# A change to a kernel

A Trainium2 kernel in raw Bass. Each change is traced through the code before it is run; then its result is given, and at the end why.

## The inputs

From the reference program:

~~~python
D_MODEL = 1024
BATCH = 1
SEQ = 2048
DEPTH = 1
CHUNK = 64
N_MEM = 256
HEAD_DIM = 64
N_Q_HEADS = 8
N_KV_HEADS = 2
Q_PER_KV = N_Q_HEADS // N_KV_HEADS
WINDOW = 128
WINDOW_CHUNKS = WINDOW // CHUNK
ATTN_WIDTH = N_Q_HEADS * HEAD_DIM
KV_WIDTH = N_KV_HEADS * HEAD_DIM
POOL_WINDOWS = (2, 4, 8, 16)
POOL_GROUPS = len(POOL_WINDOWS)
POOL_WIDTH = D_MODEL // 2
POOL_GROUP_DIM = POOL_WIDTH // POOL_GROUPS
N_X_HEADS = 4
X_HEAD_DIM = D_MODEL // 8
X_WIDTH = N_X_HEADS * X_HEAD_DIM
N_BRANCHES = 3
IN_WIDTH = ATTN_WIDTH + 2 * KV_WIDTH + POOL_WIDTH + X_WIDTH
D_FF = 4 * D_MODEL
EPS = 1e-6
NEG_INF = -1e30
kernel_name = "gated_hybrid_window_pool_memory_block"
_drawn_inputs = setup_inputs
def setup_inputs(seed: int = 0) -> dict:
    key = jax.random.key(seed)
    ks = jax.random.split(key, 20)
    f32 = jnp.float32
    def nrm(k, shape, fan_in):
        return jax.random.normal(k, shape, f32) * (fan_in ** -0.5)
    def gain(k, shape):
        return 1.0 + 0.02 * jax.random.normal(k, shape, f32)
    return {
        "x": jax.random.normal(ks[0], (BATCH, SEQ, D_MODEL), f32),
        "mem": jax.random.normal(ks[1], (BATCH, N_MEM, D_MODEL), f32),
        "norm_mix_g": gain(ks[2], (DEPTH, D_MODEL)),
        "norm_mem_g": gain(ks[3], (DEPTH, D_MODEL)),
        "w_in": nrm(ks[4], (DEPTH, D_MODEL, IN_WIDTH), D_MODEL),
        "attn_sinks": 0.5 * jax.random.normal(ks[5], (DEPTH, N_Q_HEADS), f32),
        "w_pool": nrm(ks[6], (DEPTH, POOL_GROUPS, POOL_GROUP_DIM, POOL_GROUP_DIM), POOL_GROUP_DIM),
        "pool_scale": gain(ks[7], (DEPTH, POOL_WIDTH)),
        "w_mem_kv": nrm(ks[8], (DEPTH, D_MODEL, 2 * X_WIDTH), D_MODEL),
        "w_branch_attn": nrm(ks[9], (DEPTH, ATTN_WIDTH, D_MODEL), ATTN_WIDTH),
        "w_branch_pool": nrm(ks[10], (DEPTH, POOL_WIDTH, D_MODEL), POOL_WIDTH),
        "w_branch_mem": nrm(ks[11], (DEPTH, X_WIDTH, D_MODEL), X_WIDTH),
        "w_gate": nrm(ks[12], (DEPTH, D_MODEL, N_BRANCHES * D_MODEL), D_MODEL),
        "b_gate": 0.02 * jax.random.normal(ks[13], (DEPTH, N_BRANCHES * D_MODEL), f32),
        "w_out": nrm(ks[14], (DEPTH, D_MODEL, D_MODEL), D_MODEL),
        "norm_mlp_g": gain(ks[15], (DEPTH, D_MODEL)),
        "w_up": nrm(ks[16], (DEPTH, D_MODEL, D_FF), D_MODEL),
        "w_down": nrm(ks[17], (DEPTH, D_FF, D_MODEL), D_FF),
        "norm_final_g": gain(ks[18], (D_MODEL,)),
    }
def setup_inputs(seed=0):
    import zlib
    import numpy as np
    out = dict(_drawn_inputs(seed))
    spreads = {}
    factors = {'norm_mix_g': 5.168,
     'norm_mem_g': 8.0,
     'attn_sinks': 8.0,
     'pool_scale': 17.467,
     'b_gate': 8.0,
     'norm_mlp_g': 14.234,
     'norm_final_g': 8.449}
    for name, (base, spread) in spreads.items():
        noise = np.random.default_rng([zlib.crc32(name.encode()), seed]).standard_normal(out[name].shape)
        drawn = base * np.exp(spread * noise) if base else spread * noise
        out[name] = __import__('jax').numpy.asarray(drawn.astype(out[name].dtype))
    for name, factor in factors.items():
        out[name] = (out[name] * factor).astype(out[name].dtype)
    return out
~~~

## The kernel

This version passes the check below. Parts that the changes do not touch are left out, as marked.

~~~python
import concourse.bass as bass
from concourse import mybir
from concourse.alu_op_type import AluOpType as ALU
F32 = mybir.dt.float32
F32R = mybir.dt.float32r
ACT = mybir.ActivationFunctionType
AX_X = mybir.AxisListType.X
P = 128
D = 1024
KT = D // P
SEQ = 2048
TB = 512
NBLK = SEQ // TB
TT = TB // P
CHUNK = 64
HD = 64
NQ = 8
NKV = 2
WIN_KEYS = 3 * CHUNK
GROUPS = 4
POOL_WINDOWS = (2, 4, 8, 16)
PAD = 16
NXH = 4
NMEM = 256
MT = NMEM // P
DFF = 4 * D
EPS = 1e-6
FAR = 1e30
PC = 256
ATT_SCALE = HD ** -0.5
MEM_SCALE = P ** -0.5
SLOPES = [2.0 ** (-8.0 * (h + 1) / NQ) for h in range(NQ)]
W_KV, W_Q, W_U, W_X, W_POOL = 0, 1, 3, 5, 7
W_GATE0, W_MERGE, W_OUT, W_MLP = 8, 16, 32, 36
PIECES = 68
PIECES0 = 4
G_K, G_V, G_Q, G_VT, G_UX, G_POOL = 0, 1, 2, 6, 8, 16
G_GATE0, G_MERGE, G_OUT, G_MLP, G_NEXT, G_FIN = 20, 36, 68, 84, 148, 156
TILES = 164
G0_MEM, G0_X, G0_KV, TILES0 = 0, 4, 12, 20
ATT = 4
def build(nc, a, out):
    off = [16512]
    def at(name, shape, dt, offset):
        return nc.alloc_sbuf_tensor_at(name, shape, dt, offset=offset)
    def sb(name, shape, dt=F32):
        size = 4
        for s in shape[1:]:
            size *= s
        t = at(name, shape, dt, off[0])
        off[0] += (size + 31) // 32 * 32
        return t
    KB = 1024
# ... lines 54 to 91 left out
    k_pad = sb("k_pad", [P, CHUNK + TB])
    v_pad = sb("v_pad", [P, CHUNK + TB])
    v_tm = sb("v_tm", [P, TT + 1, P])
    dist0 = sb("dist0", [P, WIN_KEYS])
    dist = sb("dist", [P, WIN_KEYS])
# ... lines 97 to 99 left out
    par = sb("par", [P, 52])
# ... lines 101 to 111 left out
    inv_cnt = sb("inv_cnt", [P, GROUPS, PAD])
    pos = sb("pos", [P, PAD])
    head = sb("head", [P, GROUPS, PAD])
    m_half = sb("m_half", [P, 4])
    ssum = sb("ssum", [P, 4])
    svar = sb("svar", [P, 4])
    srs = sb("srs", [P, 4])
    fsum = sb("fsum", [P, TT, 2])
    fvar = sb("fvar", [P, 4])
    frs = sb("frs", [P, 4])
    assert off[0] <= 229344, off[0]
    PM_MIX, PM_MLP, PM_MEM, PM_BG, PM_PS = 0, 8, 16, 24, 48
    ps = nc.alloc_psum_tensor("ps", [P, 8, 512], F32)
    def sem(name):
        return nc.alloc_semaphore(name)
    const_ld = sem("const_ld")
    row_ld = sem("row_ld")
    mem_ld = sem("mem_ld")
    x_ld = sem("x_ld")
    xres_ld = [sem("xres_ld0"), sem("xres_ld1")]
    w_ld = [sem("w_ld0"), sem("w_ld1")]
    out_st = [sem("out_st0"), sem("out_st1")]
    hi_done = sem("hi_done")
    lo_done = sem("lo_done")
    tile_done = sem("tile_done")
    emptied = [sem(f"emptied{i}") for i in range(4)]
    att_done = sem("att_done")
    misc_done = sem("misc_done")
    setup = sem("setup")
# ... lines 141 to 143 left out
    sums = sem("sums")
# ... lines 145 to 153 left out
    y_done = sem("y_done")
# ... lines 155 to 158 left out
    sum_rdy = sem("sum_rdy")
# ... lines 160 to 171 left out
    u_sq = sem("u_sq")
    fsq = sem("fsq")
    fvar_rdy = sem("fvar_rdy")
    frms_rdy = sem("frms_rdy")
    def kp(w):
        return w.rearrange("(k p) n -> p k n", p=P)
# ... lines 178 to 186 left out
    def per_row(t, n, m):
        return t[:, 0:n].rearrange("p (h o) -> p h o", o=1).broadcast_to([P, n, m])
    def by_head(t, slot, tile, paired):
        if paired:
            return t[:, slot, :, tile * P:(tile + 1) * P].rearrange("p k (g c) -> p k g c", g=NKV)
        return t[:, slot, :, :].rearrange("p k (g c) -> p k g c", g=NKV)[:, :, :, tile * HD:(tile + 1) * HD]
    block = nc.Block()
    with block:
        @block.sync
        def _(sp):
# ... lines 197 to 202 left out
            sp.dma_start(g_fin[:], a["norm_final_g"].rearrange("(o n) -> o n", o=1).broadcast_to([P, D]))\
                .then_inc(const_ld, 16)
            def load(slot, src, value=None, kt=KT, dst=None):
                if value is not None:
                    sp.wait_ge(lo_done, value)
                half = kt // 2
                if dst is None:
                    dst = (stage[:, slot, 0:half, :], stage[:, slot, half:kt, :])
                    src = (src[:, 0:half, :], src[:, half:kt, :])
                for to, part in zip(dst, src):
                    sp.dma_start(to, part).then_inc(w_ld[slot], 16)
            for n in range(PIECES0):
                load(n % 2, w_mkv[:, :, n * PC:(n + 1) * PC], n - 1 if n >= 2 else None)
            def load_q(n, value):
                load((W_Q + n) % 2, [w_q[:, :, g, n * 128:(n + 1) * 128] for g in range(NKV)], value,
                     dst=[stage[:, (W_Q + n) % 2, :, g * 128:(g + 1) * 128] for g in range(NKV)])
            with sp.Fori(0, NBLK) as b:
# ... lines 220 to 240 left out
                for j in range(4):
                    load(j % 2, w_outv[:, :, j * PC:(j + 1) * PC], lo0 + (W_OUT + j))
                    sp.wait_ge(tile_done, t0 + (G_MERGE if j < 2 else G_OUT + 4 * (j - 2) + 2))
                    sp.wait_ge(x_ld, 16)
                    sp.dma_start(xres[:, j % 2], x_rows[:, bass.ds(row_q, TT), j * PC:(j + 1) * PC])\
                        .then_inc(xres_ld[j % 2], 16)
                sp.wait_ge(tile_done, t0 + G_OUT)
                sp.wait_ge(x_ld, 16)
                sp.dma_start(x_tm[:], x_rows[:, bass.ds(row_n, TT), :]).then_inc(x_ld, 16)
# ... lines 250 to 260 left out
            for s in range(2):
                sp.wait_ge(w_ld[s], 32 * ((PIECES0 + NBLK * PIECES) // 2 + 1))
        @block.scalar
        def _(act):
            def op(*args, **kw):
                return nc.scalar.activation(*args, **kw)
            def split(slot, loads, before, kt=KT, query=False):
                act.wait_ge(w_ld[slot], loads)
                if before is not None:
                    act.wait_ge(tile_done, before)
                if query:
                    for t in range(2):
                        last = op(by_head(w_hi, slot, t, True), by_head(stage, slot, t, False), ACT.Copy)
                    last.then_inc(hi_done, 1)
                    return
                op(w_hi[:, slot, 0:kt, :], stage[:, slot, 0:kt, :], ACT.Copy).then_inc(hi_done, 1)
            def row_sums(src, t, value):
                if value is not None:
                    act.wait_ge(sums, value)
                op(sq[:].rearrange("p a n -> p (a n)"), src[:, t, :], ACT.Square,
                   accum_out=ssum[:, t:t + 1]).then_inc(sums, 1)
            act.wait_ge(mem_ld, 16)
            for t in range(MT):
                row_sums(mem_tm, t, t if t else None)
            split(0, 32, None)
            act.wait_ge(par_rdy, 1)
            for k in range(KT):
                act.wait_ge(tile_done, G0_MEM + k // 2 + 1)
                op(m_hi[:, k, :], ring[:, k // 2, (k % 2) * NMEM:(k % 2 + 1) * NMEM], ACT.Copy,
                   scale=par[:, PM_MEM + k:PM_MEM + k + 1]).then_inc(half_hi, 1)
            act.wait_ge(x_ld, 16)
            act.wait_ge(var_rdy, 1)
            for t in range(TT):
                row_sums(x_tm, t, MT + t)
            split(1, 32, None)
            for k in range(KT):
                act.wait_ge(tile_done, G0_X + k + 1)
                op(h_hi[:, k, :], ring[:, k % 4, :], ACT.Copy,
                   scale=par[:, PM_MIX + k:PM_MIX + k + 1]).then_inc(half_hi, 1)
            for n in range(PIECES0):
                if n >= 1:
                    split((n + 1) % 2, 32 * ((n + 1) // 2 + 1), G0_KV + 2 * n)
                for z in range(2):
                    q = G0_KV + 2 * n + z
                    act.wait_ge(tile_done, q + 1)
                    dst = mem_k[:, 2 * n + z, :] if n < 2 else mem_v[:, z, (n - 2) * PC:(n - 1) * PC]
                    op(dst, ring[:, q % 4, 0:PC], ACT.Copy).then_inc(emptied[q % 4], 1)
            split(1, 32 * 3, TILES0, query=True)
            with act.Fori(0, NBLK) as b:
                t0 = act.snap(b * TILES + TILES0)
                e0 = act.snap(b * (TILES // 4) + TILES0 // 4)
                b8 = act.snap(b * 8)
                att0 = act.snap(b * 24)
                half0 = act.snap(b * 32)
                ld0 = act.snap(b * (32 * PIECES // 2) + 32 * (PIECES0 // 2 + 1))
                def hi(n, before, kt=KT, query=False):
                    split(n % 2, ld0 + 32 * (n // 2), t0 + before, kt, query)
                def copy(dst, q, src=None):
                    act.wait_ge(tile_done, t0 + (q + 1))
                    op(dst, ring[:, q % 4, :] if src is None else src, ACT.Copy).then_inc(emptied[q % 4], 1)
                op(k_pad[:, 0:CHUNK], k_pad[:, TB:TB + CHUNK], ACT.Copy)
                op(v_pad[:, 0:CHUNK], v_pad[:, TB:TB + CHUNK], ACT.Copy)
                op(u_pad[:, :, 0:PAD], u_pad[:, :, TB:TB + PAD], ACT.Copy).then_inc(tails, 1)
                act.wait_ge(tails, b + 1)
                copy(k_pad[:, CHUNK:], G_K)
# ... lines 326 to 333 left out
                for i in range(TT):
                    n = W_U + i
                    hi(n + 1, G_UX + 2 * i, kt=2 if n + 1 == W_POOL else KT)
                    act.wait_ge(nb_rdy, b8 + (i + 1))
                    for h in range(NQ):
                        op(scores[:, h, :], scores[:, h, :], ACT.Exp, scale=ATT_SCALE,
# ... lines 340 to 346 left out
                    for z in range(2):
                        last = op(pt_b[:, 4 * z:4 * z + 4, :].rearrange("p h n -> p (h n)"),
                                  ps[0:HD, ATT + 2 + z, :], ACT.Copy)
                    last.then_inc(pt_rdy, 1)
                    act.wait_ge(att_done, att0 + (3 * i + 3))
                    if i == 0:
                        for s in range(2):
                            act.wait_ge(out_st[s], half0)
                    op(y0_hi[:, :, i * P:(i + 1) * P], ps[:, ATT, :].rearrange("p (t n) -> p t n", n=P),
                       ACT.Copy).then_inc(y_hi_done, 1)
                hi(W_GATE0, G_POOL)
                act.wait_ge(pooled, b + 1)
                for g in range(GROUPS):
                    op(y1_hi[:, g, :], win_sum[:, g, PAD:], ACT.Copy).then_inc(pooled_hi, 1)
                for g in range(GROUPS):
                    act.wait_ge(tile_done, t0 + (G_POOL + g + 1))
                    op(y1_hi[:, g, :], ring[:, g, :], ACT.Copy,
                       scale=par[:, PM_PS + g:PM_PS + g + 1]).then_inc(half_hi, 1)
                for j in range(4):
                    hi(W_GATE0 + 2 * j + 1, G_GATE0 + 4 * j, kt=4)
                    act.wait_ge(nb_rdy, b8 + (j + 5))
                    for h in range(NXH):
                        last = op(m_scores[:, h, :], ps[:, ATT + h // 2, (h % 2) * NMEM:(h % 2 + 1) * NMEM],
                                  ACT.Exp, scale=MEM_SCALE, bias=nb[:, h:h + 1], accum_out=den[:, h:h + 1])
                    last.then_inc(ex_done, 1)
                    for z in range(2):
                        q = G_GATE0 + 4 * j + z
                        act.wait_ge(emptied[2 + z], e0 + q // 4)
                        act.wait_ge(tile_done, t0 + (q + 1))
                        op(temp[:, z, :], ring[:, z, :], ACT.Tanh, scale=0.5,
                           bias=half_bg[:, 2 * j + z:2 * j + z + 1]).then_inc(emptied[z], 1)
# ... lines 378 to 384 left out
                    op(y2_hi[:, :, j * P:(j + 1) * P], ps[:, ATT, :].rearrange("p (t n) -> p t n", n=P),
                       ACT.Copy).then_inc(y_hi_done, 1)
                for z in range(2):
                    act.wait_ge(emptied[2 + z], e0 + G_MERGE // 4)
                with act.Fori(0, 4) as j:
                    qj = act.snap(t0 + (j * 8 + G_MERGE))
                    ldj = act.snap(ld0 + (j * 64 + 32 * (W_MERGE // 2)))
                    sj = act.snap(b * 16 + j * 4)
                    for g in range(2):
                        split(1 - g, ldj + 32 * g, qj + 2 * g, kt=KT if g == 0 else 4)
                        for z in range(2):
                            if z == 0:
                                act.wait_ge(sum_rdy, sj)
                            act.wait_ge(tile_done, qj + (2 * g + z + 1))
                            op(temp[:, 2 * g + z, :], ring[:, 2 * g + z, :], ACT.Tanh, scale=0.5,
                               bias=half_bg[:, bass.ds(j * 2 + (8 * (g + 1) + z), 1)])\
                                .then_inc(emptied[2 * g + z], 1)
                    split(1, ldj + 32, qj + 4, kt=4)
                    split(0, ldj + 64, qj + 6)
                act.wait_ge(tile_done, t0 + (G_OUT - 4))
                for m in range(KT):
                    act.wait_ge(sum_rdy, b * 16 + (4 * (m // 2) + 3 + m % 2))
                    op(h_hi[:, m, :], resid[:, m, :], ACT.Copy, scale=0.5).then_inc(mrg_hi, 1)
                for j in range(4):
                    hi(W_OUT + 1 + j, G_OUT + 4 * j)
                    for z in range(2):
                        m = 2 * j + z
                        act.wait_ge(mrg_lo, b8 + (m + 1))
                        copy(resid[:, m, :], G_OUT + 4 * j + z)
                    for z in range(2):
                        m = 2 * j + z
                        act.wait_ge(emptied[2 + z], e0 + (G_OUT // 4 + j + 1))
                        if m >= 2:
                            act.wait_ge(sq_add, b8 + (m - 1))
                        op(sq[:, z, :], resid[:, m, :], ACT.Square).then_inc(sq_rdy, 1)
                for k in range(KT):
                    act.wait_ge(hm_full, b8 + (k + 1))
                    op(h_hi[:, k, :], temp[:, k % 4, :], ACT.Copy).then_inc(hm_hi, 1)
                act.wait_ge(x_ld, b * 16 + 32)
                for t in range(TT):
                    row_sums(x_tm, t, b * 4 + (MT + TT + t))
                with act.Fori(0, 4) as c:
                    qc = act.snap(t0 + (c * 16 + G_MLP))
                    ldc = act.snap(ld0 + (c * 128 + 32 * (W_MLP // 2)))
                    uc = act.snap(b * 32 + c * 8)
                    for i in range(4):
                        split(1 - i % 2, ldc + 32 * ((i + 1) // 2), qc + 2 * i)
                        for z in range(2):
                            t = 2 * i + z
                            act.wait_ge(u_sq, uc + t - 1 if t >= 2 else uc)
                            act.wait_ge(tile_done, qc + (t + 1))
                            op(temp[:, z, :], ring[:, t % 4, :], ACT.Relu).then_inc(relu_rdy, 1)
                            act.wait_ge(relu_rdy, uc + (t + 1))
                            op(u_hi[:, t, :], temp[:, z, :], ACT.Square).then_inc(u_hi_done, 1)
                    for i in range(4):
                        split(1 - i % 2, ldc + 32 * ((i + 5) // 2), qc + (8 + 2 * i))
                for k in range(KT):
                    act.wait_ge(tile_done, t0 + (G_NEXT + k + 1))
                    op(h_hi[:, k, :], ring[:, k % 4, :], ACT.Copy,
                       scale=par[:, PM_MIX + k:PM_MIX + k + 1]).then_inc(half_hi, 1)
                hi(PIECES + 1, G_NEXT, query=True)
                for t in range(TT):
                    for z in range(2):
                        q = G_FIN + 2 * t + z
                        act.wait_ge(fsq, b8 + (2 * t + z))
                        act.wait_ge(tile_done, t0 + (q + 1))
                        op(sq[:, z, :], ring[:, q % 4, :], ACT.Square, accum_out=fsum[:, t, z:z + 1]).then_inc(fsq, 1)
        @block.vector
        def _(dve):
            v = nc.vector
            def low(slot, value, kt=KT, query=False):
                dve.wait_ge(hi_done, value)
                if query:
                    for t in range(2):
                        last = v.tensor_tensor(by_head(w_lo, slot, t, True), by_head(stage, slot, t, False),
                                               by_head(w_hi, slot, t, True).bitcast(F32), ALU.subtract)
                    last.then_inc(lo_done, 1)
                    return
                v.tensor_tensor(w_lo[:, slot, 0:kt, :], stage[:, slot, 0:kt, :], w_hi[:, slot, 0:kt, :].bitcast(F32),
                                ALU.subtract).then_inc(lo_done, 1)
            dve.wait_ge(setup, 1)
            v.scalar_tensor_tensor(out=dist[:], in0=dist0[:], scalar=-1.0, in1=dist0[:], op0=ALU.mult, op1=ALU.max)\
                .then_inc(d, 1)
            for g, w in enumerate(POOL_WINDOWS):
                v.tensor_scalar(inv_cnt[:, g, :], pos[:], float(w), None, ALU.min).then_inc(d, 1)
            dve.wait_ge(d, 5)
            v.reciprocal(inv_cnt[:], inv_cnt[:])
            v.memset(dist[0:CHUNK, 2 * CHUNK:], FAR)
            v.memset(dist[CHUNK:P, 0:CHUNK], FAR).then_inc(d, 1)
            dve.wait_ge(d, 6)
            v.tensor_copy(dist0[:], dist[:]).then_inc(d, 1)
            dve.wait_ge(d, 7)
            v.memset(dist0[0:CHUNK, 0:CHUNK], FAR).then_inc(d, 1)
            dve.wait_ge(const_ld, 32)
            v.tensor_scalar(sink8[:], sink[:], 1.0 / ATT_SCALE, None, ALU.mult).then_inc(d, 1)
            v.tensor_scalar(g_fin[:], g_fin[:], float(D) ** 0.5, None, ALU.mult).then_inc(d, 1)
            dve.wait_ge(misc_done, 1)
            v.tensor_copy(par[:], ps[:, 6, 0:52]).then_inc(d, 1)
            dve.wait_ge(d, 11)
            v.tensor_scalar(half_bg[:], par[:, PM_BG:PM_BG + 24], 0.5, None, ALU.mult).then_inc(par_rdy, 1)
            def norm_rows(tm, nt, done, before):
                dve.wait_ge(sums, done)
                v.tensor_scalar(svar[:, 0:nt], ssum[:, 0:nt], D * EPS, None, ALU.add).then_inc(var_rdy, 1)
                dve.wait_ge(rms_rdy, before + 1)
                for t in range(nt):
                    last = v.tensor_scalar(tm[:, t, :], tm[:, t, :], srs[:, t:t + 1], float(D) ** 0.5,
                                           ALU.mult, ALU.mult)
                last.then_inc(xn_rdy, 1)
            def low_rows(k, src, g0, dst, hi_src, value, sem_):
                dve.wait_ge(half_hi, value)
                return v.scalar_tensor_tensor(out=dst, in0=src, scalar=par[:, g0 + k:g0 + k + 1],
                                              in1=hi_src.bitcast(F32), op0=ALU.mult, op1=ALU.subtract)\
                    .then_inc(sem_, 1)
# ... lines 498 to 509 left out
            D_BLK = 35
            with dve.Fori(0, NBLK) as b:
# ... lines 512 to 518 left out
                def chained(ins):
                    ins.then_inc(d, 1)
                    step[0] += 1
                    dve.wait_ge(d, dd + step[0])
                def lo(n, kt=KT, query=False):
                    low(n % 2, p0 + (n + 1), kt, query)
                lo(W_Q + 1, query=True)
                lo(W_U)
                for i in range(TT):
# ... lines 528 to 540 left out
                    if i == 0:
                        v.tensor_copy(dist0[:], dist[:]).then_inc(d, 1)
                        step[0] += 1
                    lo(n + 1, kt=2 if n + 1 == W_POOL else KT)
                    dve.wait_ge(ex_done, b8 + (i + 1))
                    chained(v.tensor_tensor(den2[:], den[:], es[:], ALU.add))
                    chained(v.reciprocal(rd[:], den2[:]))
# ... lines 548 to 568 left out
                for j in range(4):
                    dve.wait_ge(att_done, att0 + (3 * j + 13))
                    chained(v.tensor_reduce(mx[:, 0:NXH], ps[:, ATT:ATT + 2, :].rearrange("p a (h n) -> p (a h) n", h=2),
                                            AX_X, ALU.max))
                    v.tensor_scalar(nb[:, 0:NXH], mx[:, 0:NXH], -MEM_SCALE, None, ALU.mult).then_inc(nb_rdy, 1)
                    lo(W_GATE0 + 2 * j + 1, kt=4)
                    dve.wait_ge(ex_done, b8 + (j + 5))
                    chained(v.reciprocal(rd[:, 0:NXH], den[:, 0:NXH]))
                    v.tensor_tensor(m_scores[:], m_scores[:], per_row(rd, NXH, NMEM), ALU.mult).then_inc(p_rdy, 1)
                    lo(W_GATE0 + 2 * j + 2)
                    for z in range(2):
                        q = G_GATE0 + 4 * j + 2 + z
                        dve.wait_ge(emptied[z], e0 + (q // 4 + 1))
                        dve.wait_ge(tile_done, t0 + (q + 1))
                        v.scalar_tensor_tensor(out=resid[:, 2 * j + z, :], in0=temp[:, z, :], scalar=1.0,
                                               in1=ring[:, 2 + z, :], op0=ALU.add, op1=ALU.mult)\
                            .then_inc(emptied[2 + z], 1)
                    dve.wait_ge(y_hi_done, b8 + (j + 5))
                    v.tensor_tensor(y2_lo[:, :, j * P:(j + 1) * P], ps[:, ATT, :].rearrange("p (t n) -> p t n", n=P),
                                    y2_hi[:, :, j * P:(j + 1) * P].bitcast(F32), ALU.subtract).then_inc(y_done, 1)
                with dve.Fori(0, 4) as j:
                    qj = dve.snap(t0 + (j * 8 + G_MERGE))
# ... lines 591 to 604 left out
                for m in range(KT):
                    dve.wait_ge(mrg_hi, b8 + (m + 1))
                    v.scalar_tensor_tensor(out=h_lo[:, m, :], in0=resid[:, m, :], scalar=0.5,
                                           in1=h_hi[:, m, :].bitcast(F32), op0=ALU.mult, op1=ALU.subtract)\
                        .then_inc(mrg_lo, 1)
                for j in range(4):
                    lo(W_OUT + 1 + j)
                    for z in range(2):
                        m = 2 * j + z
                        q = G_OUT + 4 * j + 2 + z
                        dve.wait_ge(emptied[z], e0 + (q // 4 + 1))
                        dve.wait_ge(tile_done, t0 + (q + 1))
                        v.tensor_tensor(resid[:, m, :], resid[:, m, :], ring[:, 2 + z, :], ALU.add)\
                            .then_inc(emptied[2 + z], 1)
                dve.wait_ge(misc_done, b * 2 + 2)
                v.tensor_scalar(fvar[:], ps[:, ATT, 0:TT], D * EPS, None, ALU.add).then_inc(nvar_rdy, 1)
                dve.wait_ge(nrms_rdy, b + 1)
                for t in range(TT):
# ... lines 623 to 626 left out
                for k in range(KT + 2):
                    if k >= 2:
                        dve.wait_ge(hm_hi, b8 + (k - 1))
                        v.tensor_tensor(h_lo[:, k - 2, :], temp[:, (k - 2) % 4, :], h_hi[:, k - 2, :].bitcast(F32),
                                        ALU.subtract).then_inc(hm_lo, 1)
                    if k < KT:
                        if k >= 4:
                            dve.wait_ge(hm_lo, b8 + (k - 3))
                        v.scalar_tensor_tensor(out=temp[:, k % 4, :], in0=resid[:, k, :],
                                               scalar=par[:, PM_MLP + k:PM_MLP + k + 1], in1=ps[:, ATT + 1, :],
                                               op0=ALU.mult, op1=ALU.mult).then_inc(hm_full, 1)
                norm_rows(x_tm, TT, b * 4 + (MT + 2 * TT), b + 2)
                with dve.Fori(0, 4) as c:
# ... lines 640 to 642 left out
                    for i in range(4):
                        low(1 - i % 2, pc + (i + 2))
                        for z in range(2):
                            t = 2 * i + z
                            dve.wait_ge(relu_rdy, uc + (t + 1))
                            v.tensor_tensor(temp[:, 2 + z, :], temp[:, z, :], temp[:, z, :], ALU.mult).then_inc(u_sq, 1)
                            dve.wait_ge(u_sq, uc + (t + 1))
                            dve.wait_ge(u_hi_done, uc + (t + 1))
                            v.tensor_tensor(u_lo[:, t, :], temp[:, 2 + z, :], u_hi[:, t, :].bitcast(F32),
                                            ALU.subtract).then_inc(emptied[t % 4], 1)
                    for i in range(4):
                        low(1 - i % 2, pc + (i + 6))
                        for z in range(2):
# ... lines 656 to 658 left out
                                            ALU.add).then_inc(emptied[t % 4], 1)
                for k in range(KT):
                    low_rows(k, ring[:, k % 4, :], PM_MIX, h_lo[:, k, :], h_hi[:, k, :],
                             b * 12 + (2 * KT + 4 + k + 1), emptied[k % 4])
                lo(PIECES + 1, query=True)
                for t in range(TT):
                    dve.wait_ge(fsq, b8 + (2 * t + 2))
                    v.tensor_scalar(fvar[:, t:t + 1], fsum[:, t, 0:1], fsum[:, t, 1:2], D * EPS, ALU.add, ALU.add)\
                        .then_inc(fvar_rdy, 1)
                    dve.wait_ge(frms_rdy, b * 4 + (t + 1))
                    dve.wait_ge(out_st[t % 2], b * 32 + 16 * (t // 2))
                    for z in range(2):
                        q = G_FIN + 2 * t + z
                        v.scalar_tensor_tensor(out=out_tm[:, t % 2, z * 512:(z + 1) * 512], in0=ring[:, q % 4, :],
                                               scalar=frs[:, t:t + 1], in1=g_fin[:, z * 512:(z + 1) * 512],
                                               op0=ALU.mult, op1=ALU.mult).then_inc(emptied[q % 4], 1)
                assert step[0] == D_BLK, step[0]
        @block.gpsimd
        def _(pool):
            g_ = nc.gpsimd
            g_.memset(ident[:], 0.0).then_inc(win, 1)
            g_.memset(ones[:], 1.0)
            g_.memset(m_half[:], -0.5)
            g_.memset(k_pad[:, TB:], 0.0)
            g_.memset(v_pad[:, TB:], 0.0)
            g_.memset(u_pad[:, :, TB:], 0.0)
            g_.iota(dist0[:], [[-1, WIN_KEYS]], base=CHUNK, channel_multiplier=1,
                    allow_small_or_imprecise_dtypes=True)
            g_.iota(pos[:], [[1, PAD]], base=1, channel_multiplier=0, allow_small_or_imprecise_dtypes=True)
            pool.wait_ge(win, 1)
            g_.affine_select(out=ident[:], in_=ident[:], compare_op=ALU.not_equal, fill=1.0, base=0,
                             pattern=[[-1, P]], channel_multiplier=1).then_inc(setup, 1)
            def power(dst, src, n, wait_sem, value, done):
                pool.wait_ge(wait_sem, value)
                g_.tensor_tensor(dst, src, m_half[:, 0:n], ALU.pow).then_inc(done, 1)
            power(srs[:, 0:MT], svar[:, 0:MT], MT, var_rdy, 1, rms_rdy)
            power(srs[:], svar[:], TT, var_rdy, 2, rms_rdy)
            with pool.Fori(0, NBLK) as b:
# ... lines 697 to 701 left out
                for z in range(4):
                    pool.wait_ge(emptied[z], e0 + (G_UX // 4 + 1))
                steps = 0
                for g in range(GROUPS):
                    src = u_pad[:, g, :]
                    for s in range(g + 1):
                        dst = win_sum[:, g, :] if (g - s) % 2 == 0 else win_tmp[:]
                        sh, first = 2 ** s, 2 ** (s + 1) - 1
                        if steps:
                            pool.wait_ge(win, w0 + steps)
                        g_.tensor_tensor(dst[:, first:], src[:, first:], src[:, first - sh:PAD + TB - sh], ALU.add)\
                            .then_inc(win, 1)
                        steps += 1
                        src = dst
                for j in range(4):
                    ej = e0 + (j * 2 + G_MERGE // 4)
                    sj = b16 + j * 4
                    for g in range(2):
                        for z in range(2):
                            if g:
                                pool.wait_ge(sum_rdy, sj + (z + 1))
                            else:
                                pool.wait_ge(emptied[2 + z], e0 + G_MERGE // 4)
                            pool.wait_ge(emptied[2 * g + z], ej + 2)
                            dst = resid[:, 2 * j + z, :]
                            g_.tensor_tensor(dst, dst, temp[:, 2 * g + z, :], ALU.add).then_inc(sum_rdy, 1)
                for m in range(KT):
                    pool.wait_ge(sq_rdy, b8 + (m + 1))
                    if m == 1:
                        g_.tensor_tensor(sq_sum[:], sq[:, 0, :], sq[:, 1, :], ALU.add).then_inc(sq_add, 2)
                    elif m > 1:
                        pool.wait_ge(sq_add, b8 + m)
                        g_.tensor_tensor(sq_sum[:], sq_sum[:], sq[:, m % 2, :], ALU.add).then_inc(sq_add, 1)
                power(frs[:], fvar[:], TT, nvar_rdy, b + 1, nrms_rdy)
                power(srs[:], svar[:], TT, var_rdy, b + 3, rms_rdy)
                for t in range(TT):
                    power(frs[:, t:t + 1], fvar[:, t:t + 1], 1, fvar_rdy, b * 4 + (t + 1), frms_rdy)
                    for z in range(2):
                        q = G_FIN + 2 * t + z
                        pool.wait_ge(emptied[q % 4], e0 + (q // 4 + 1))
                    pool.dma_start(out_rows[:, bass.ds(b * TT + t, 1), :].rearrange("p t n -> p (t n)"), out_tm[:, t % 2, :])\
                        .then_inc(out_st[t % 2], 16)
            for s in range(2):
                pool.wait_ge(out_st[s], 32 * NBLK)
        @block.tensor
        def _(pe):
            mm = nc.tensor.matmul
            def product(dst, wh, wl, xh, xl, first, last):
                mm(dst, wh, xh, start=first, stop=False)
                mm(dst, wh, xl, start=False, stop=False)
                return mm(dst, wl, xh, start=False, stop=last)
            def transpose(dst, src, n=P):
                return nc.tensor.transpose(dst, src, ident[0:n, 0:n])
# ... lines 755 to 781 left out
                        if n < 2:
                            last = product(ring[:, q % 4, 0:PC], wh[:, c], wl[:, c], xh, xl, k == 0, k == KT - 1)
                        else:
                            last = product(ring[:, q % 4, 0:PC], xh[:, c], xl[:, c], wh, wl, k == 0, k == KT - 1)
                    last.then_inc(tile_done, 1)
            with pe.Fori(0, NBLK) as b:
                t0 = None
                e0 = pe.snap(b * (TILES // 4) + TILES0 // 4)
                b8 = pe.snap(b * 8)
                p0 = pe.snap(b * PIECES + PIECES0)
                def gemm(slot, z, bank, xh, xl, kt=KT, ready=None):
                    for k in range(kt):
                        if ready is not None:
                            ready(k)
                        wh, wl = w_hi[:, slot, k, z * P:(z + 1) * P], w_lo[:, slot, k, z * P:(z + 1) * P]
                        last = product(ring[:, bank, :], wh, wl, xh[:, k, :], xl[:, k, :], k == 0, k == kt - 1)
                    last.then_inc(tile_done, 1)
                def piece(n, q0, xh, xl, kt=KT, ready=None):
                    pe.wait_ge(lo_done, p0 + (n + 1))
                    for z in range(2):
                        q = q0 + z
                        pe.wait_ge(emptied[q % 4], e0 + q // 4)
                        gemm(n % 2, z, q % 4, xh, xl, kt, ready if z == 0 else None)
                piece(W_KV, G_K, h_hi, h_lo, ready=lambda k: pe.wait_ge(emptied[k % 4], e0 + k // 4 - 3))
                for n in range(2):
                    piece(W_Q + n, G_Q + 2 * n, h_hi, h_lo)
# ... lines 808 to 812 left out
                last.then_inc(tile_done, 1)
                transpose(ring[0:CHUNK, G_VT % 4 + 1, 0:P], v_pad[:, TB:TB + CHUNK]).then_inc(tile_done, 1)
                for i in range(TT):
                    if i == 0:
                        for q in range(G_Q, G_Q + 4):
                            pe.wait_ge(emptied[q % 4], e0 + (q // 4 + 1))
                    pe.wait_ge(y_done, b8 + i)
                    for h in range(NQ):
                        g, t = h // 4, h % 4
                        last = mm(ps[:, ATT + h // 2, (h % 2) * WIN_KEYS:(h % 2 + 1) * WIN_KEYS],
                                  q_att[g * HD:(g + 1) * HD, t, i * P:(i + 1) * P],
                                  k_pad[g * HD:(g + 1) * HD, i * P:i * P + WIN_KEYS], start=True, stop=True)
                    last.then_inc(att_done, 1)
                    piece(W_U + i, G_UX + 2 * i, h_hi, h_lo)
                    pe.wait_ge(p_rdy, b8 + (i + 1))
                    for h in range(NQ):
                        transpose(ps[:, ATT + h // 4, (h % 4) * P:(h % 4 + 1) * P], scores[:, h, 0:P])
                    for h in range(NQ):
                        last = transpose(ps[0:HD, ATT + 2 + h // 4, (h % 4) * P:(h % 4 + 1) * P], scores[:, h, P:])
                    last.then_inc(att_done, 1)
                    pe.wait_ge(pt_rdy, b8 + (i + 1))
                    if i == 0:
                        for z in range(2):
# ... lines 836 to 841 left out
                    last.then_inc(att_done, 1)
                pe.wait_ge(lo_done, p0 + (W_POOL + 1))
                for g in range(GROUPS):
                    pe.wait_ge(pooled_lo, b * 4 + (g + 1))
                    pe.wait_ge(emptied[g], e0 + G_POOL // 4)
                    c = slice((g % 2) * P, (g % 2 + 1) * P)
                    product(ring[:, g, :], w_hi[:, 1, g // 2, c], w_lo[:, 1, g // 2, c],
                            y1_hi[:, g, :], y1_lo[:, g, :], True, True).then_inc(tile_done, 1)
                for j in range(4):
                    n, q = W_GATE0 + 2 * j, G_GATE0 + 4 * j
                    pe.wait_ge(y_done, b8 + (j + 4))
                    for h in range(NXH):
                        if j == 0:
                            pe.wait_ge(emptied[h], e0 + ((G_UX + 4) // 4 + 1))
                        last = mm(ps[:, ATT + h // 2, (h % 2) * NMEM:(h % 2 + 1) * NMEM],
                                  q_mem[:, h, j * P:(j + 1) * P], mem_k[:, h, :], start=True, stop=True)
                    last.then_inc(att_done, 1)
                    piece(n, q, h_hi, h_lo)
                    pe.wait_ge(p_rdy, b8 + (j + 5))
                    for h in range(NXH):
                        for t in range(MT):
# ... lines 863 to 866 left out
                    piece(n + 1, q + 2, y0_hi, y0_lo, kt=4)
                    pe.wait_ge(pt_rdy, b8 + (j + 5))
                    for h in range(NXH):
                        for t in range(MT):
# ... lines 871 to 873 left out
                with pe.Fori(0, 4) as j:
                    ej = pe.snap(e0 + (j * 2 + G_MERGE // 4))
                    pj = pe.snap(p0 + (j * 4 + W_MERGE))
                    for r, (xh, xl, kt) in enumerate(((h_hi, h_lo, KT), (h_hi, h_lo, KT),
                                                      (y1_hi, y1_lo, 4), (y2_hi, y2_lo, 4))):
                        pe.wait_ge(lo_done, pj + (r + 1))
                        if r == 3:
                            pe.wait_ge(y_done, b8 + 8)
                        for z in range(2):
                            bank = (2 * r + z) % 4
                            pe.wait_ge(emptied[bank], ej + r // 2)
                            gemm(r % 2, z, bank, xh, xl, kt)
                for j in range(4):
                    pe.wait_ge(xres_ld[j % 2], b * 32 + (16 * (j // 2) + 16))
# ... lines 888 to 893 left out
                    piece(W_OUT + j, G_OUT + 4 * j + 2, h_hi, h_lo,
                          ready=(lambda k: pe.wait_ge(mrg_lo, b8 + (k + 1))) if j == 0 else None)
                pe.wait_ge(sq_add, b8 + 8)
                for t in range(TT):
                    last = mm(ps[:, ATT, t:t + 1], sq_sum[:, t * P:(t + 1) * P], ones[:, 0:1], start=True, stop=True)
# ... lines 899 to 901 left out
                with pe.Fori(0, 4) as c:
                    ec = pe.snap(e0 + (c * 4 + G_MLP // 4))
                    pc = pe.snap(p0 + (c * 8 + W_MLP))
                    for half, (xh, xl) in enumerate(((h_hi, h_lo), (u_hi, u_lo))):
                        for i in range(4):
                            pe.wait_ge(lo_done, pc + (4 * half + i + 1))
                            for z in range(2):
# ... lines 909 to 911 left out
                                if i == 0 and z == 0:
                                    ready = (lambda k: pe.wait_ge(hm_lo, b8 + (k + 1))) if half == 0 else \
                                        (lambda k: pe.wait_ge(emptied[k % 4], ec + (k // 4 + 1)))
                                gemm(i % 2, z, t % 4, xh, xl, KT, ready)
# ... lines 916 to 930 left out
_INS = ["x", "mem", "norm_mix_g", "norm_mem_g", "w_in", "attn_sinks", "w_pool", "pool_scale", "w_mem_kv",
        "w_branch_attn", "w_branch_pool", "w_branch_mem", "w_gate", "b_gate", "w_out", "norm_mlp_g", "w_up",
        "w_down", "norm_final_g"]
def kernel(**inputs):
# ... lines 935 to 939 left out
    for name in _INS:
        arrays[f"in_{name}"] = np.ascontiguousarray(inputs[name])
        aps[name] = nc.dram_tensor(f"in_{name}", arrays[f"in_{name}"].shape, F32, kind="ExternalInput").ap()
    out = nc.dram_tensor("out", (1, SEQ, D), F32, kind="ExternalOutput").ap()
# ... lines 944 to 947 left out
~~~

## The check

Each version is built for the chip and then run in the instruction-level simulator with its race detector on. The run must end, and the outputs must be finite and agree with the reference within bounds. A version can fail by a data race, a semaphore race, a deadlock, NaN or inf, wrong values, a read of memory that it has not written, or a refusal by the build. The simulator fills memory that was never written with NaN and refuses most reads of bytes that still belong to an earlier tile.

## Change 1, to the kernel above

~~~diff
--- before.py
+++ after.py
@@ -30,7 +30,7 @@
 ATT_SCALE = HD ** -0.5
 MEM_SCALE = P ** -0.5
 SLOPES = [2.0 ** (-8.0 * (h + 1) / NQ) for h in range(NQ)]
-W_KV, W_Q, W_U, W_X, W_POOL = 0, 1, 3, 5, 7
+W_KV, W_Q, W_U, W_POOL = 0, 1, 3, 7
 W_GATE0, W_MERGE, W_OUT, W_MLP = 8, 16, 32, 36
 PIECES = 68
 PIECES0 = 4
@@ -283,6 +283,7 @@
             for t in range(MT):
                 row_sums(mem_tm, t, t if t else None)
             split(0, 32, None)
+            op(fsum[:, :, 0], ssum[:, 0:TT], ACT.Copy).then_inc(fsq, 1)
             act.wait_ge(par_rdy, 1)
             for k in range(KT):
                 act.wait_ge(tile_done, G0_MEM + k // 2 + 1)
@@ -351,7 +352,7 @@
                     act.wait_ge(att_done, att0 + (3 * i + 3))
                     if i == 0:
                         for s in range(2):
-                            act.wait_ge(out_st[s], half0)
+                            act.wait_ge(out_st[s], half0 + 1)
                     op(y0_hi[:, :, i * P:(i + 1) * P], ps[:, ATT, :].rearrange("p (t n) -> p t n", n=P),
                        ACT.Copy).then_inc(y_hi_done, 1)
                 hi(W_GATE0, G_POOL)
@@ -394,7 +395,7 @@
                         split(1 - g, ldj + 32 * g, qj + 2 * g, kt=KT if g == 0 else 4)
                         for z in range(2):
                             if z == 0:
-                                act.wait_ge(sum_rdy, sj)
+                                act.wait_ge(sum_rdy, sj + 1)
                             act.wait_ge(tile_done, qj + (2 * g + z + 1))
                             op(temp[:, 2 * g + z, :], ring[:, 2 * g + z, :], ACT.Tanh, scale=0.5,
                                bias=half_bg[:, bass.ds(j * 2 + (8 * (g + 1) + z), 1)])\
@@ -403,7 +404,7 @@
                     split(0, ldj + 64, qj + 6)
                 act.wait_ge(tile_done, t0 + (G_OUT - 4))
                 for m in range(KT):
-                    act.wait_ge(sum_rdy, b * 16 + (4 * (m // 2) + 3 + m % 2))
+                    act.wait_ge(sum_rdy, b * 16 + (4 * (m // 2) + 4 + m % 2))
                     op(h_hi[:, m, :], resid[:, m, :], ACT.Copy, scale=0.5).then_inc(mrg_hi, 1)
                 for j in range(4):
                     hi(W_OUT + 1 + j, G_OUT + 4 * j)
@@ -431,7 +432,7 @@
                         split(1 - i % 2, ldc + 32 * ((i + 1) // 2), qc + 2 * i)
                         for z in range(2):
                             t = 2 * i + z
-                            act.wait_ge(u_sq, uc + t - 1 if t >= 2 else uc)
+                            act.wait_ge(u_sq, uc + (t if t >= 2 else 1))
                             act.wait_ge(tile_done, qc + (t + 1))
                             op(temp[:, z, :], ring[:, t % 4, :], ACT.Relu).then_inc(relu_rdy, 1)
                             act.wait_ge(relu_rdy, uc + (t + 1))
@@ -446,7 +447,7 @@
                 for t in range(TT):
                     for z in range(2):
                         q = G_FIN + 2 * t + z
-                        act.wait_ge(fsq, b8 + (2 * t + z))
+                        act.wait_ge(fsq, b8 + (2 * t + z + 1))
                         act.wait_ge(tile_done, t0 + (q + 1))
                         op(sq[:, z, :], ring[:, q % 4, :], ACT.Square, accum_out=fsum[:, t, z:z + 1]).then_inc(fsq, 1)
         @block.vector
@@ -468,8 +469,8 @@
             for g, w in enumerate(POOL_WINDOWS):
                 v.tensor_scalar(inv_cnt[:, g, :], pos[:], float(w), None, ALU.min).then_inc(d, 1)
             dve.wait_ge(d, 5)
-            v.reciprocal(inv_cnt[:], inv_cnt[:])
-            v.memset(dist[0:CHUNK, 2 * CHUNK:], FAR)
+            v.reciprocal(inv_cnt[:], inv_cnt[:]).then_inc(u_sq, 1)
+            v.memset(dist[0:CHUNK, 2 * CHUNK:], FAR).then_inc(y_done, 1)
             v.memset(dist[CHUNK:P, 0:CHUNK], FAR).then_inc(d, 1)
             dve.wait_ge(d, 6)
             v.tensor_copy(dist0[:], dist[:]).then_inc(d, 1)
@@ -646,7 +647,7 @@
                             t = 2 * i + z
                             dve.wait_ge(relu_rdy, uc + (t + 1))
                             v.tensor_tensor(temp[:, 2 + z, :], temp[:, z, :], temp[:, z, :], ALU.mult).then_inc(u_sq, 1)
-                            dve.wait_ge(u_sq, uc + (t + 1))
+                            dve.wait_ge(u_sq, uc + (t + 2))
                             dve.wait_ge(u_hi_done, uc + (t + 1))
                             v.tensor_tensor(u_lo[:, t, :], temp[:, 2 + z, :], u_hi[:, t, :].bitcast(F32),
                                             ALU.subtract).then_inc(emptied[t % 4], 1)
@@ -662,11 +663,11 @@
                              b * 12 + (2 * KT + 4 + k + 1), emptied[k % 4])
                 lo(PIECES + 1, query=True)
                 for t in range(TT):
-                    dve.wait_ge(fsq, b8 + (2 * t + 2))
+                    dve.wait_ge(fsq, b8 + (2 * t + 3))
                     v.tensor_scalar(fvar[:, t:t + 1], fsum[:, t, 0:1], fsum[:, t, 1:2], D * EPS, ALU.add, ALU.add)\
                         .then_inc(fvar_rdy, 1)
                     dve.wait_ge(frms_rdy, b * 4 + (t + 1))
-                    dve.wait_ge(out_st[t % 2], b * 32 + 16 * (t // 2))
+                    dve.wait_ge(out_st[t % 2], b * 32 + (16 * (t // 2) + 1))
                     for z in range(2):
                         q = G_FIN + 2 * t + z
                         v.scalar_tensor_tensor(out=out_tm[:, t % 2, z * 512:(z + 1) * 512], in0=ring[:, q % 4, :],
@@ -678,9 +679,9 @@
             g_ = nc.gpsimd
             g_.memset(ident[:], 0.0).then_inc(win, 1)
             g_.memset(ones[:], 1.0)
-            g_.memset(m_half[:], -0.5)
-            g_.memset(k_pad[:, TB:], 0.0)
-            g_.memset(v_pad[:, TB:], 0.0)
+            g_.memset(m_half[:], -0.5).then_inc(sum_rdy, 1)
+            g_.memset(k_pad[:, TB:], 0.0).then_inc(out_st[0], 1)
+            g_.memset(v_pad[:, TB:], 0.0).then_inc(out_st[1], 1)
             g_.memset(u_pad[:, :, TB:], 0.0)
             g_.iota(dist0[:], [[-1, WIN_KEYS]], base=CHUNK, channel_multiplier=1,
                     allow_small_or_imprecise_dtypes=True)
@@ -719,7 +720,7 @@
                     for g in range(2):
                         for z in range(2):
                             if g:
-                                pool.wait_ge(sum_rdy, sj + (z + 1))
+                                pool.wait_ge(sum_rdy, sj + (z + 2))
                             else:
                                 pool.wait_ge(emptied[2 + z], e0 + G_MERGE // 4)
                             pool.wait_ge(emptied[2 * g + z], ej + 2)
@@ -742,7 +743,7 @@
                     pool.dma_start(out_rows[:, bass.ds(b * TT + t, 1), :].rearrange("p t n -> p (t n)"), out_tm[:, t % 2, :])\
                         .then_inc(out_st[t % 2], 16)
             for s in range(2):
-                pool.wait_ge(out_st[s], 32 * NBLK)
+                pool.wait_ge(out_st[s], 32 * NBLK + 1)
         @block.tensor
         def _(pe):
             mm = nc.tensor.matmul
@@ -785,7 +786,6 @@
                             last = product(ring[:, q % 4, 0:PC], xh[:, c], xl[:, c], wh, wl, k == 0, k == KT - 1)
                     last.then_inc(tile_done, 1)
             with pe.Fori(0, NBLK) as b:
-                t0 = None
                 e0 = pe.snap(b * (TILES // 4) + TILES0 // 4)
                 b8 = pe.snap(b * 8)
                 p0 = pe.snap(b * PIECES + PIECES0)
@@ -816,7 +816,7 @@
                     if i == 0:
                         for q in range(G_Q, G_Q + 4):
                             pe.wait_ge(emptied[q % 4], e0 + (q // 4 + 1))
-                    pe.wait_ge(y_done, b8 + i)
+                    pe.wait_ge(y_done, b8 + (i + 1))
                     for h in range(NQ):
                         g, t = h // 4, h % 4
                         last = mm(ps[:, ATT + h // 2, (h % 2) * WIN_KEYS:(h % 2 + 1) * WIN_KEYS],
@@ -849,7 +849,7 @@
                             y1_hi[:, g, :], y1_lo[:, g, :], True, True).then_inc(tile_done, 1)
                 for j in range(4):
                     n, q = W_GATE0 + 2 * j, G_GATE0 + 4 * j
-                    pe.wait_ge(y_done, b8 + (j + 4))
+                    pe.wait_ge(y_done, b8 + (j + 5))
                     for h in range(NXH):
                         if j == 0:
                             pe.wait_ge(emptied[h], e0 + ((G_UX + 4) // 4 + 1))
@@ -878,7 +878,7 @@
                                                       (y1_hi, y1_lo, 4), (y2_hi, y2_lo, 4))):
                         pe.wait_ge(lo_done, pj + (r + 1))
                         if r == 3:
-                            pe.wait_ge(y_done, b8 + 8)
+                            pe.wait_ge(y_done, b8 + 9)
                         for z in range(2):
                             bank = (2 * r + z) % 4
                             pe.wait_ge(emptied[bank], ej + r // 2)
~~~

### Trace

1. The hunks, in the order of the diff:
 - Constants: `W_X` goes, and `W_POOL` stays 7.
 - Scalar prologue: a new Copy reads `ssum[:, 0:TT]`, writes `fsum[:, :, 0]` and adds 1 to `fsq`.
 - Scalar: the `out_st` wait before `y0_hi` rises by 1.
 - Scalar: two `sum_rdy` waits rise by 1.
 - Scalar: the `u_sq` wait is rewritten, and the `fsq` wait rises by 1.
 - Vector prologue: the reciprocal adds 1 to `u_sq`, and the `dist` memset adds 1 to `y_done`.
 - Vector: the waits on `u_sq`, `fsq` and `out_st` rise by 1.
 - Pool prologue: the memset of `m_half` adds 1 to `sum_rdy`; those of `k_pad` and `v_pad` add 1 to `out_st[0]` and `out_st[1]`.
 - Pool: the `sum_rdy` wait and the final `out_st` wait rise by 1.
 - Tensor: `t0 = None` goes, and three `y_done` waits rise by 1.

2. Names. Do any printed lines still use `W_X`? The printed pieces use `W_KV`, `W_Q`, `W_U`, `W_POOL` and later constants, and no printed line names `W_X`. The loads in lines 220 to 240 are left out, so a use there cannot be settled. The tensor block's `t0` was None, so no arithmetic could rest on it.

3. `u_sq`. The reciprocal lifts it to 1 before any loop.
 - For c = 0 in block 0, uc = 0. At t = 0 and t = 1 Scalar waits for 1, which the prologue gives.
 - At t = 2 the old wait was uc + 1 and the new one is uc + 2: the prologue plus the Vector multiply for t = 0, which is the last reader of `temp[:, 0]`.
 - At t = 7 the wait is 7, meaning the multiplies for t = 0 to 5.
 - Vector waits uc + t + 2 after its own multiply t, which is 1 + (t + 1).
 - At c = 1, uc = 8 and the value on entry is 9, so the shift holds.

4. `y_done`. The `dist` memset gives 1. For b = 0, i = 0 the old wait was 0 and the new one is 1. For i = 3 it is 4, the prologue plus three increments. The memory branch waits b8 + j + 5, and the merge waits b8 + 9 after eight increments per block. The increments for the first four rows stand in left-out lines, but the arithmetic matches the old values plus one. PE cannot stall at i = 0, because the memset needs only `setup`, which Pool's prologue supplies, and `d >= 5`, which Vector's own setup supplies.

5. `sum_rdy`. The memset of `m_half` gives 1. Per j there are four additions, at g = 0 z = 0, 1 and g = 1 z = 0, 1.
 - Pool with g = 1, z = 0 waits sj + 2, which is the prologue plus the first addition. With z = 1 it waits sj + 3.
 - Scalar at j = 1 waits 4 + 1, which is all four additions of j = 0.
 - For m = 0 the new wait is 4, the prologue plus three additions, and the third is the g = 1, z = 0 addition into `resid[:, 0]`. For m = 1 it is 5, the fourth.
 - For m = 7 it is 12 + 4 + 1 = 17, the end of the block's 16.
 Each threshold names the same addition as before.

6. `out_st`. Each one starts at 1 from a Pool memset.
 - Vector at b = 0, t = 0 waits 1; at t = 2 it waits 17, one full DMA above the offset.
 - Scalar at b = 1 waits 33, and Pool's end waits 32·4 + 1 = 129.
 Can the memset's 1 stand in for one of the sixteen DMA increments? At 17 with the memset counted, all 16 are needed. Vector waits for 1 before it writes `out_tm`, and Pool issues the DMA only after `emptied` from those writes, so the memset precedes the DMA. The Trainium skill's DMA page asks that a DMA semaphore be dedicated, be 0 at first DMA use and be waited on in multiples of 16. These values break that advice, yet by counting, every wait still means the full increment. Whether the builder objects is not shown, so this stays a lesser risk.

7. `fsq`. The prologue Copy gives 1. Scalar at t = 0, z = 0 waits b8 + 1, and Vector at t = 0 waits b8 + 3, which is 1 plus two Squares. For t = 3 Vector waits b8 + 9, the prologue plus eight. The wait for 1 also orders the Copy's write of `fsum` before the first accumulator write into it. The counts hold, so what is left is the operand of the new Copy.

8. Who has written `ssum[:, 0:TT]` when the Copy runs? TT = TB // P = 512 // 128 = 4, and `ssum = sb("ssum", [P, 4])`, so the Copy reads columns 0 to 3. Before it, Scalar runs `for t in range(MT): row_sums(mem_tm, t, ...)` with MT = 256 // 128 = 2, and the accumulator goes to `accum_out=ssum[:, t:t + 1]`. That fills columns 0 and 1 only. Columns 2 and 3 are first written by `for t in range(TT): row_sums(x_tm, t, MT + t)`, further down the same Scalar stream, after `var_rdy` and the whole `half_hi` loop. Does another engine fill them? Pool's printed setup memsets `ident`, `ones`, `m_half`, `k_pad`, `v_pad` and `u_pad`, and Vector only reads `ssum`. The tensor comes from `sb`, so its bytes are its own unless a left-out `at` overlays them. So two of the four columns are never written at this point and hold the NaN fill.

9. Order of the columns that are written. Row t = 1 raises `sums` to 2, but the last Scalar wait on `sums` before the Copy is `sums >= 1`, at row 1. Between them stands only the Copy of `split(0, 32, None)`, whose `hi_done` Scalar does not wait on. The Vector page of the Trainium skill reports a ScalarE accumulator output read stale by the next op without a semaphore. One op intervenes here; for a ScalarE pair that gap is not stated to be enough. `ssum[:, 1]` is therefore also read without an ordering wait, a second fault of the race kind at the same instruction.

10. Would the values matter later? The NaN lands in `fsum[:, 2, 0]` and `fsum[:, 3, 0]`. The accumulators at t = 2 and 3 replace them before Vector reads, so the final outputs need not carry NaN. The read itself still occurs, in the prologue.

11. Weighing. The shifted counts close. The Copy of `ssum[:, 0:TT]` reads columns 2 and 3 before anything has written them, on every schedule, early in the prologue. The unordered read of column 1 at the same instruction is the rival, and a NaN report is another face of the first fault. The forecast is that the version fails with a read of unwritten memory.

Verdict before the run: it reads memory that it has not written, or goes out of bounds (chance of passing: 4 in 100).

### Result

The version failed with a data race.

~~~text
RaceCondition: Single-core race (core 0)
READ(ssum_109) without proper synchronization with prior op WRITE(ssum_109) which is Activation instruction #2, but this READ is only synchronized with Activation instructions through #1.
Prior Instruction I-507 : ACT Activation wait:S[sums]>=1 out=[dt.float32@sq_82_set:[[1024, 128], [1, 1024]], dt.float32@ssum_109_set+1:[[4, 128], [1, 1]]] in=[dt.float32@mem_tm_77_set+1024:[[2048, 128], [1, 1024]], 0, 1, 0] func=ActivationFunctionType.Square  update:S[sums]++1
Current Instruction I-510 : ACT Activation out=[dt.float32@fsum_112_set:[[8, 128], [2, 4]]] in=[dt.float32@ssum_109_set:[[4, 128], [1, 4]], 0, 1, 0] func=ActivationFunctionType.Copy  update:S[fsq]++1
~~~

## Trying a fix

Step 9 found it: I-510 reads `ssum` after `sums >= 1`, while I-507, Activation instruction #2, writes column 1. Step 8's unwritten columns 2 and 3 sit in the same read. A repair must place the Copy behind all four row sums and wait `sums >= MT + TT`.

~~~diff
--- before.py
+++ after.py
@@ -284,5 +284,4 @@
                 row_sums(mem_tm, t, t if t else None)
             split(0, 32, None)
-            op(fsum[:, :, 0], ssum[:, 0:TT], ACT.Copy).then_inc(fsq, 1)
             act.wait_ge(par_rdy, 1)
             for k in range(KT):
@@ -294,4 +293,6 @@
             for t in range(TT):
                 row_sums(x_tm, t, MT + t)
+            act.wait_ge(sums, MT + TT)
+            op(fsum[:, :, 0], ssum[:, 0:TT], ACT.Copy).then_inc(fsq, 1)
             split(1, 32, None)
             for k in range(KT):
~~~

The `x_tm` loop writes columns 0 to 3 and ends with `sums` at 6, so the new wait covers every byte that the Copy reads. Scalar alone raises `sums`, so the wait cannot deadlock, and `fsq` still reaches 1 before the block loop. The main risk is a second fault in the shifted counts, such as the mixed increments of `out_st` or an unshifted wait in a left-out line; the printed counts close, so passing is likely. Chance of passing: 85 in 100.

The patched version stopped with an error in the simulator.

~~~text
RuntimeError: Attempt to update semaphore #108 out_st0 in software dma but it must start at 0 and instead its value is 1
~~~

### A second try, on top of the first

The first fault is gone: the race on `ssum` is no longer reported, and another fault that it hid now shows. The message says that a software DMA may update `out_st0` only if it starts at 0, but its value is 1. The Pool prologue's `g_.memset(k_pad[:, TB:], 0.0).then_inc(out_st[0], 1)`, added by the change, makes that 1 before Pool's first output `dma_start` adds 16. The `v_pad` memset does the same to `out_st[1]`, which the third row's neighbour would meet at t = 1. Step 6 counted the thresholds correctly but called the start value a lesser risk. A repair must leave both semaphores to the DMAs, so both increments go, and the three waits on `out_st` lose their added 1.

~~~diff
--- before.py
+++ after.py
@@ -354,5 +354,5 @@
                     if i == 0:
                         for s in range(2):
-                            act.wait_ge(out_st[s], half0 + 1)
+                            act.wait_ge(out_st[s], half0)
                     op(y0_hi[:, :, i * P:(i + 1) * P], ps[:, ATT, :].rearrange("p (t n) -> p t n", n=P),
                        ACT.Copy).then_inc(y_hi_done, 1)
@@ -669,5 +669,5 @@
                         .then_inc(fvar_rdy, 1)
                     dve.wait_ge(frms_rdy, b * 4 + (t + 1))
-                    dve.wait_ge(out_st[t % 2], b * 32 + (16 * (t // 2) + 1))
+                    dve.wait_ge(out_st[t % 2], b * 32 + 16 * (t // 2))
                     for z in range(2):
                         q = G_FIN + 2 * t + z
@@ -682,6 +682,6 @@
             g_.memset(ones[:], 1.0)
             g_.memset(m_half[:], -0.5).then_inc(sum_rdy, 1)
-            g_.memset(k_pad[:, TB:], 0.0).then_inc(out_st[0], 1)
-            g_.memset(v_pad[:, TB:], 0.0).then_inc(out_st[1], 1)
+            g_.memset(k_pad[:, TB:], 0.0)
+            g_.memset(v_pad[:, TB:], 0.0)
             g_.memset(u_pad[:, :, TB:], 0.0)
             g_.iota(dist0[:], [[-1, WIN_KEYS]], base=CHUNK, channel_multiplier=1,
@@ -745,5 +745,5 @@
                         .then_inc(out_st[t % 2], 16)
             for s in range(2):
-                pool.wait_ge(out_st[s], 32 * NBLK + 1)
+                pool.wait_ge(out_st[s], 32 * NBLK)
         @block.tensor
         def _(pe):
~~~

Both `out_st` semaphores now start at 0 and take only DMA increments, two of 16 per block, so the waits stand at multiples of 16 and the last is 128, as in the passing version. The simulator had already reached the first output DMA, which comes after the shifted waits on `u_sq`, `y_done`, `sum_rdy` and the first `fsq`. What remains is later blocks, where those counts keep the same offset of 1, so a pass is likely. Chance of passing: 93 in 100.

The patched version passed the check.

The pass confirms that with `out_st` left to the DMAs the start-value refusal is gone; the patched version was not run on a chip. The patch cures both faults and gives up only the shift of `out_st`. No run tested each hunk alone. "which the third row's neighbour would meet at t = 1" is muddled: the first DMA to raise `out_st[1]` is that of t = 1, the second row tile. "What remains is later blocks" is too short a list: Vector's `fsq` waits of block 0 for t = 2 and 3 also lie beyond the first output DMA.

## Why change 1 failed

The deciding rule is the first message's: being later on the same queue does not order a read after a write. In the passing kernel no printed Scalar line reads `ssum`; Vector reads it behind `dve.wait_ge(sums, done)`.

The second fault's rule is the second message's, and the skill's DMA page cited in step 6 agrees: a software DMA's semaphore is 0 at its first DMA use, whatever the later counts. Before the change the printed lines raise `out_st` by DMAs alone.

On the race, likely only the checker objects. The hazard class that step 9 cites is real. The copied values are dead, though: `accum_out=fsum[:, t, z:z + 1]` replaces every copied element before Vector reads `fsum`. No chip run shows it.

The trace in hindsight. Step 11 weighed wrongly. Step 9 had the reported pair, but step 11 called it "the rival" and put the unwritten columns first, as if only those failed "on every schedule". The missing wait is equally fixed in the program. Both faults sit in one instruction, so which check speaks first was assumed; the printed description of the check gave no ground for that order.

Step 8's fault stands in the code: columns 2 and 3 had no writer yet. The run stopped on the race and did not report it, and it was not run alone. The patched version has neither, since all four columns are written and waited for before the Copy.

Step 6 quoted the rule that a DMA semaphore is 0 at first DMA use, then let the counts outweigh it as "a lesser risk". It was a certain failure, hidden behind the race.

Step 11's "another face" is doubtful as far as the outputs go, because step 10 shows that the values are replaced.

Step 3 calls the Vector multiply the last reader of `temp[:, 0]`, but Scalar's own Square into `u_hi` reads it too. That Square precedes the Relu of t = 1, whose `relu_rdy` increment Scalar waits for before the next Relu into `temp[:, 0]`, so the count in step 3 holds.

To carry over. When a change adds a read of bytes that the same queue wrote earlier, an accumulator output included, check that a wait, direct or through other engines, or an explicit drain covers the last writer's completion before the read. If the same read also covers unwritten columns, count the missing wait as no less certain a failure. Check that a software DMA's semaphore is 0 at its first DMA, even where every shifted count closes.
